# A change to a kernel

A Trainium2 kernel in Tile for eight cores. Each change is traced through the code before it is run; then its result is given, and at the end why.

## The inputs

From the reference program:

~~~python
D_MODEL = 1024
BATCH = 1
SEQ = 512
DEPTH = 2
N_MIXERS = 2
N_A = (DEPTH + 1) // 2
N_B = DEPTH // 2
HG_EXPAND = 128
HG_HEADS = D_MODEL // 128
HG_FDIM = HG_HEADS * HG_EXPAND
HG_VDIM = D_MODEL // HG_HEADS
HG_CHUNK = 64
FOX_HEAD_DIM = 64
FOX_HEADS = D_MODEL // FOX_HEAD_DIM
FOX_BLOCK = 128
D_FF = 4 * D_MODEL
N_MOD = 6
EPS = 1e-6
kernel_name = "hybrid_hgrn2_fox_adaln_block"
_drawn_inputs = setup_float32
def setup_float32(seed: int = 0) -> dict:
    key = jax.random.key(0)
    ks = jax.random.split(key, 20)
    D, F = D_MODEL, HG_FDIM
    nrm = jax.random.normal
    return {
        "x": nrm(ks[0], (BATCH, SEQ, D), jnp.float32),
        "c": nrm(ks[1], (BATCH, D), jnp.float32),
        "w_mod": nrm(ks[2], (DEPTH, D, N_MOD * D), jnp.float32) * (0.5 * D ** -0.5),
        "b_mod": nrm(ks[3], (DEPTH, N_MOD * D), jnp.float32) * 0.02,
        "norm1_w": 1.0 + 0.05 * nrm(ks[4], (DEPTH, D), jnp.float32),
        "norm2_w": 1.0 + 0.05 * nrm(ks[5], (DEPTH, D), jnp.float32),
        "hg_w_in": nrm(ks[6], (N_A, D, 2 * F + 2 * D), jnp.float32) * D ** -0.5,
        "hg_w_out": nrm(ks[7], (N_A, D, D), jnp.float32) * D ** -0.5,
        "hg_lb": 0.5 * nrm(ks[8], (DEPTH + 1, F), jnp.float32),
        "hg_gn_w": 1.0 + 0.05 * nrm(ks[9], (N_A, HG_VDIM), jnp.float32),
        "fox_w_in": nrm(ks[10], (N_B, D, 4 * D + FOX_HEADS), jnp.float32) * D ** -0.5,
        "fox_b_f": jax.random.uniform(ks[11], (N_B, FOX_HEADS), jnp.float32, 1.0, 4.0),
        "fox_qn_w": 1.0 + 0.05 * nrm(ks[12], (N_B, FOX_HEAD_DIM), jnp.float32),
        "fox_kn_w": 1.0 + 0.05 * nrm(ks[13], (N_B, FOX_HEAD_DIM), jnp.float32),
        "fox_w_out": nrm(ks[14], (N_B, D, D), jnp.float32) * D ** -0.5,
        "mlp_w1": nrm(ks[15], (DEPTH, D, D_FF), jnp.float32) * D ** -0.5,
        "mlp_w2": nrm(ks[16], (DEPTH, D_FF, D), jnp.float32) * D_FF ** -0.5,
        "final_w": 1.0 + 0.05 * nrm(ks[17], (D,), jnp.float32),
    }
def setup_float32(seed=0):
    import zlib
    import numpy as np
    out = dict(_drawn_inputs(seed))
    spreads = {}
    factors = {'norm1_w': 3.949,
     'hg_lb': 8.0,
     'hg_gn_w': 4.854,
     'fox_qn_w': 21.494,
     'fox_kn_w': 8.0,
     'norm2_w': 4.5}
    for name, (base, spread) in spreads.items():
        noise = np.random.default_rng([zlib.crc32(name.encode()), seed]).standard_normal(out[name].shape)
        drawn = base * np.exp(spread * noise) if base else spread * noise
        out[name] = __import__('jax').numpy.asarray(drawn.astype(out[name].dtype))
    for name, factor in factors.items():
        out[name] = (out[name] * factor).astype(out[name].dtype)
    return out
def setup_inputs():
    return {k: jnp.asarray(v).astype(jnp.bfloat16) for k, v in setup_float32(0).items()}
~~~

## The kernel

This version passes the check below. Parts that the changes do not touch are left out, as marked.

~~~python
import numpy as np
import concourse.bass as bass
from concourse import mybir
AF = mybir.ActivationFunctionType
ALU = mybir.AluOpType
AX = mybir.AxisListType
BF = mybir.dt.bfloat16
F32 = mybir.dt.float32
G = [list(range(8))]
R8 = ("core_a", "core_b", "hbm")
EPS = 1e-6
D, S = 1024, 512
NH = 2
N = S // NH
NB = N // 128
# ... lines 16 to 45 left out
def kernel(tc, ins, outs):
# ... lines 47 to 49 left out
    with es:
        cp = es.enter_context(tc.tile_pool(name="cp", bufs=1))
        wk = es.enter_context(tc.tile_pool(name="wk", bufs=2))
        pp = es.enter_context(tc.tile_pool(name="pp", bufs=1, space=bass.MemoryType.PSUM))
        ET = mybir.EngineType
        with tc.manual_schedule(engines={ET.PE, ET.Activation, ET.DVE, ET.Pool, ET.SP}):
            _body(tc, nc, ins, outs, cp, wk, pp)
def _body(tc, nc, ins, outs, cp, wk, pp):
    import ml_dtypes
    C = _consts()
    V, SC, PE, PL = nc.vector, nc.scalar, nc.tensor, nc.gpsimd
    ctr = [0]
    def nm(p):
        ctr[0] += 1
        return f"{p}_{ctr[0]}"
    def sb(shape, dt=F32, name="t"):
        return cp.tile(shape, dt, name=nm(name))
    def wt(shape, dt=F32, tag="t", bufs=2):
        return wk.tile(shape, dt, name=nm(tag), tag=tag, bufs=bufs)
# ... lines 69 to 77 stand in the diff
    late = np.concatenate([C["causal"], C["bd"], C["sel"], C["tri"]], 1).astype(ml_dtypes.bfloat16)
    early_d = nc.inline_tensor(early, name="consts_early")
    late_d = nc.inline_tensor(late, name="consts_late")
    oneh_d = nc.inline_tensor(np.repeat(np.eye(8, dtype=np.float32)[:, None, :], 128, 1), name="onehot8")
    def ld(out, in_):
        nc.sync.dma_start(out=out, in_=in_)
    def gate(ap):
        V.memset(ap, 0.0)
    c_col = sb([128, 1], BF, "c_col")
    ld(c_col[:], ins["c"][:, :].rearrange("o p -> p o"))
    xtok = sb([128, 4, 128], BF, "xtok")
    nc.scalar.dma_start(out=xtok[:], in_=ins["x"][0].rearrange("(p b) d -> p b d", b=4))
    cst = sb([128, early.shape[1]], BF, "cst")
    ld(cst[:], early_d[:, :])
    identb = cst[:, 0:128]
    maskb = cst[:, 128:320].rearrange("p (l m) -> p l m", l=6)
    wmod = [sb([128, 6144], BF, "wmod") for _ in range(2)]
    ld(wmod[0][:, 0:2048], ins["w_mod"][0][:, 0:2048])
    pid_sp = nc.sync.partition_id()
    hw = wt([128, 8, 512], BF, "hw1", 1)
    hwd = ins["hg_w_in"][0].rearrange("(k p) c -> p k c", p=128)
    def load_hw(i):
# ... lines 100 to 113 stand in the diff
    pwr = sb([128, 4], F32, "pwr")
    V.memset(pwr[:], -0.5)
    onesf = sb([128, 128], F32, "onesf")
    PL.memset(onesf[:], 1.0)
    nf = sb([6, S], BF, "nf")
    AT = sb([128, 4, 128], BF, "AT")
    PL.memset(AT[:], 0.0)
    th = sb([128, 1], F32, "cth")
    SC.activation(th[:], c_col[:], AF.Tanh, scale=0.5)
    ch = sb([128, 1], F32, "ch")
    V.tensor_scalar(ch[:], th[:], 0.5, 0.5, op0=ALU.mult, op1=ALU.add)
    cact = sb([128, 1], BF, "cact")
    V.tensor_mul(cact[:], ch[:], c_col[:])
    p = pso()
    for b in range(4):
        PE.matmul(p[:, b * 128:(b + 1) * 128], lhsT=xtok[:, b, :], rhs=identb, start=True, stop=True)
    xown = sb([128, S], F32, "xown")
# ... lines 131 to 136 stand in the diff
    xT = wt([128, 8, S], BF, "xf", 1)
    coll = {}
    def open_exchanges(which, tiles):
        if "cm" in coll:
            coll["cm"].__exit__(None, None, None)
        if which is None:
            return
        coll["tiles"] = tiles
        coll["cm"] = tc.collective(replica_groups=G, shared_outs=[t[:] for t in tiles.values()], sems=len(tiles), stream="x")
        coll["cc"] = coll["cm"].__enter__()
        coll["sem"] = dict(zip(tiles, coll["cc"].sems))
    def send(key, src, a2a=False):
        cc, dst, sem = coll["cc"], coll["tiles"][key], coll["sem"][key]
        if a2a:
            inc = cc.remote_dma_broadcast_einops(dst[:], src, remote_sem=sem, rearrange="R p S f -> S p R f")
        else:
            inc = cc.remote_dma_broadcast_einops(dst[:], src, remote_sem=sem, repeat="R p f -> S p R f")
        cc.wait_inc(sem, inc, acquire=[dst[:]])
# ... lines 155 to 161 left out
        "mod0b": sb([128, 8, 32], F32, "mevery"), "o0": big("exA"), "o1": big("exA"), "x0": big("exA"), "x1": big("exA"),
# ... lines 163 to 171 left out
    def mod_send(key, l, a, b):
        n = b - a
        p = pss()
        for m in range(a, b):
            PE.matmul(p[:, m - a:m - a + 1], lhsT=wmod[l][:, m * 128:(m + 1) * 128], rhs=cact[:], start=True, stop=True)
        mine = sb([128, n], F32, "mmine")
        V.tensor_copy(mine[:], p[:, 0:n])
        return send(key, mine[:])
# ... lines 180 to 183 left out
    mev = mod_send("mod0a", 0, 0, 16)
    gate(hw[0:1, 0, 384:385])
    load_hw(3)
    gate(hw[0:1, 0, 256:257])
    load_hw(2)
    ld(wmod[0][:, 2048:6144], ins["w_mod"][0][:, 2048:6144])
    oneh = sb([128, 8], F32, "oneh")
    ld(oneh[:], oneh_d[bass.ds(pid_sp, 1), :, :].rearrange("o p k -> (o p) k"))
    rows2 = sb([11, 128], BF, "rows2")
    ld(rows2[0:8, :], ins["final_w"][:].rearrange("(k p) -> k p", p=128))
    ld(rows2[8:9, :], ins["hg_gn_w"][:, :])
    ld(rows2[9:10, :].rearrange("o (t d) -> o t d", t=2), ins["fox_qn_w"][:, :].unsqueeze(1).to_broadcast([1, 2, 64]))
    ld(rows2[10:11, :].rearrange("o (t d) -> o t d", t=2), ins["fox_kn_w"][:, :].unsqueeze(1).to_broadcast([1, 2, 64]))
    ho = sb([128, 8, 128], BF, "ho")
    ld(ho[:], ins["hg_w_out"][0].rearrange("(k p) c -> p k c", p=128))
    w1 = [sb([128, 8, 512], BF, "w1")]
    w2 = [sb([128, 4, 1024], BF, "w2") for _ in range(2)]
    ld(w1[0][:], ins["mlp_w1"][0].rearrange("(k p) c -> p k c", p=128))
    ld(w2[0][:], ins["mlp_w2"][0].rearrange("(k p) c -> p k c", p=128))
    p = pss()
# ... lines 204 to 235 stand in the diff
        V.tensor_reduce(dst, tmp[:], axis=AX.X, op=ALU.add)
    def split_cols(rc, nb):
        hl = wt([128, 2, nb], BF, f"hl{nb}")
# ... lines 239 to 250 stand in the diff
        var = wt([128, nb], F32, f"var{nb}")
        V.tensor_scalar(var[:], ss[:], 1.0 / D, EPS, op0=ALU.mult, op1=ALU.add)
        r = wt([128, nb], F32, f"rs{nb}")
        PL.tensor_tensor(r[:], var[:], pwr[:, 0:nb], op=ALU.pow)
        sd = wt([128, nb], BF, f"sd{nb}")
        V.tensor_mul(sd[:], var[:], r[:])
        hl = split_cols(r[:], nb)
# ... lines 258 to 269 stand in the diff
    st0a = stats_a(xsse, 4)
    mod_recv(0, 0, 16, mev)
    A1 = sb([128, 8], F32, "A1")
    V.tensor_scalar(A1[:], mod[0][:, 8:16], 1.0, None, op0=ALU.add)
    V.tensor_mul(A1[:], A1[:], n1w[0])
    shb = {}
    def make_sh(l, i):
        t = sb([128, 8], BF, "shb")
        V.tensor_copy(t[:], mod[l][:, 24 * i:24 * i + 8])
        shb[l, i] = t
    for k in range(8):
        if k % 4 == 3:
            SC.activation(xT[:, k, :], xT[:, k, :], AF.Copy, scale=A1[:, k:k + 1])
        else:
            V.tensor_scalar(xT[:, k, :], xT[:, k, :], A1[:, k:k + 1], None, op0=ALU.mult)
        if k == 1:
            make_sh(0, 0)
    def bias_cols(sh, w, chunks, ncol):
        p = pss()
        for m in chunks:
            mw = min(128, ncol - m * 128)
            for k in range(8):
                PE.matmul(p[0:mw, m:m + 1], lhsT=w[:, k, m * 128:m * 128 + mw], rhs=sh[:, k:k + 1], start=(k == 0), stop=(k == 7))
        bc = sb([128, 5], BF, "bcol")
        lo, hi = chunks[0], min(chunks[-1] + 1, 4)
        V.tensor_copy(bc[:, lo:hi], p[:, lo:hi])
        if chunks[-1] == 4:
            V.tensor_copy(bc[0:ncol - 512, 4:5], p[0:ncol - 512, 4:5])
        return bc
    def bias_rows(bc, r, chunks, ncol):
        p = pss()
        for m in chunks:
            if m < 4:
                PE.matmul(p[0:1, m * 128:(m + 1) * 128], lhsT=bc[:, m:m + 1], rhs=identb, start=True, stop=True)
        lo, hi = chunks[0] * 128, min(chunks[-1] + 1, 4) * 128
        SC.activation(r[:, lo:hi], p[0:1, lo:hi], AF.Copy)
        if chunks[-1] == 4:
            mw = ncol - 512
            p = pss()
            PE.matmul(p[0:1, 0:mw], lhsT=bc[0:mw, 4:5], rhs=identb[0:mw, 0:mw], start=True, stop=True)
            V.tensor_copy(r[:, 512:ncol], p[0:1, 0:mw])
    def mm8(p, w, c0, cn, xa):
        for k in range(8):
            PE.matmul(p, lhsT=w[:, k, c0:c0 + cn], rhs=xa[:, k, :], start=(k == 0), stop=False)
    def r1(p, c0, cn, brow, std_row):
        PE.matmul(p, lhsT=brow[0:1, c0:c0 + cn], rhs=std_row[:], start=False, stop=True)
    def mm8_tok(p, w, c0, cn, xa, b):
        for k in range(8):
            PE.matmul(p, lhsT=xa[:, k, b * 128:(b + 1) * 128], rhs=w[:, k, c0:c0 + cn], start=(k == 0), stop=False)
    def r1_tok(p, c0, cn, brow, std_row, b):
        PE.matmul(p, lhsT=std_row[:, b * 128:(b + 1) * 128], rhs=brow[0:1, c0:c0 + cn], start=False, stop=True)
    xa = xT
    bc0 = bias_cols(shb[0, 0], hw, [0, 1], 512)
    pf = psb()
    mm8(pf[:], hw, 0, 128, xa)
    st = stats_b(st0a, 4)
# ... lines 326 to 342 stand in the diff
    V.tensor_scalar(KLs[0][:], zf[:], kb[:], ka[:], op0=ALU.mult, op1=ALU.add)
    tots = [T]
    for lev in range(1, 8):
        nt = wt([128, S >> lev], F32, f"tot{lev}", 1)
        t3 = tots[-1][:].rearrange("p (n two) -> p n two", two=2)
        PL.tensor_mul(nt[:], t3[:, :, 0], t3[:, :, 1])
# ... lines 349 to 368 stand in the diff
                bias_rows(bc1, hbrow, [2, 3], 512)
            r1_tok(pv[:, (b % 2) * 128:(b % 2 + 1) * 128], 384, 128, hbrow, std_row, b)
# ... lines 371 to 381 stand in the diff
            blk, i = g // 4, g % 4
            o_ = (blk % 2) * 192 + lev * 32
            PE.matmul(pa[blk // 2][32 * i:32 * i + 32, o_:o_ + 32], lhsT=k[:, g * 32:(g + 1) * 32], rhs=q[:, g * 32:(g + 1) * 32], start=True, stop=True, tile_position=(0, 32 * i))
# ... lines 385 to 402 stand in the diff
                PE.matmul(p67[64 * (g % 2):64 * (g % 2) + 32, o_:o_ + 32], lhsT=KL[:, g * 64:g * 64 + 32], rhs=QR[:, g * 64 + 32:g * 64 + 64], start=True, stop=True, tile_position=(0, 64 * (g % 2)))
        else:
# ... lines 405 to 432 stand in the diff
        V.tensor_mul(am[:, 2 * i:2 * i + 2, :, :], pa[i][:, 0:384].rearrange("p (b l t) -> p b l t", b=2, l=6), maskb.unsqueeze(1).to_broadcast([128, 2, 6, 32]))
        with nc.allow_low_precision(reason="one level is nonzero per entry"):
            V.tensor_reduce(a32[:, 2 * i:2 * i + 2, :], am[:, 2 * i:2 * i + 2, :, :].rearrange("p b l t -> p b t l"), axis=AX.X, op=ALU.add)
# ... lines 436 to 447 stand in the diff
    V.tensor_copy(cols2[:], p[:, 0:11])
    gnh = sb([128, 1], F32, "gnh")
    V.tensor_scalar(gnh[:], cols2[:, 8:9], 0.5, None, op0=ALU.mult)
# ... lines 451 to 494 stand in the diff
    cst2 = sb([128, late.shape[1]], BF, "cst2")
    bfbc = sb([128, 2], BF, "bfbc")
    fwd = ins["fox_w_in"][0].rearrange("(k p) c -> p k c", p=128)
    w1.append(wt([128, 8, 512], BF, "hw1", 1))
    causb = cst2[:, 0:128]
    bdb = cst2[:, 128:256]
    selb = cst2[:, 256:512].rearrange("p (h m) -> p h m", h=2)
    trib = cst2[:, 512:640]
    def load_wmod1(i):
        gate(wmod[1][0:1, i * 3072:i * 3072 + 1])
        ld(wmod[1][:, i * 3072:(i + 1) * 3072], ins["w_mod"][1][:, i * 3072:(i + 1) * 3072])
    def load_fw(i):
        sec = (0, 1, 3, 2)[i]
        gate(fw[0:1, 0, i * 128:i * 128 + 1])
        ld(fw[:, :, i * 128:(i + 1) * 128], fwd[:, :, bass.ds(pid_sp * 128 + sec * 1024, 128)])
    def load_fz():
        gate(fw[0:1, 0, 512:513])
# ... lines 512 to 514 left out
    def load_fo():
        gate(fo[0:1, 0, 0:1])
        ld(fo[:], ins["fox_w_out"][0].rearrange("(k p) c -> p k c", p=128))
# ... lines 518 to 520 left out
    def load_w2(i):
        gate(w2[1][0:1, 2 * i, 0:1])
        ld(w2[1][:, 2 * i:2 * i + 2, :], ins["mlp_w2"][1].rearrange("(k p) c -> p k c", p=128)[:, 2 * i:2 * i + 2, :])
# ... lines 524 to 543 left out
    def sumsq(x, h):
        sq = wt([128, N], BF, "sq")
# ... lines 546 to 553 left out
    def send_x(h, A):
        x = xres[h]
        xa = wt([128, N], BF, "xa")
# ... lines 557 to 559 left out
    def send_final(h):
        x = xres[h]
        xa = wt([128, N], BF, "xa")
# ... lines 563 to 570 left out
    def outproj(h, w, g, A):
        p = pso()
        for k in range(8):
            PE.matmul(p[:, 0:N], lhsT=w[:, k, :], rhs=o[h][:, k, :], start=(k == 0), stop=(k == 7))
        xn = wt([128, N], F32, "xn", 2)
        V.scalar_tensor_tensor(xn[:], p[:, 0:N], g, xres[h], op0=ALU.mult, op1=ALU.add)
        xres[h] = xn[:]
        yield from send_x(h, A)
    def mlpsum(h, A):
        p = pso()
        for k in range(8):
            PE.matmul(p[:, 0:N], lhsT=identb, rhs=recvs[h][:, k, :], start=(k == 0), stop=(k == 7))
        y = wt([128, N], F32, "tf")
        V.tensor_mul(y[:], p[:, 0:N], gr2s[h][:])
        xn = wt([128, N], F32, "xn2", 2)
        V.tensor_add(xn[:], y[:], xres[h])
        xres[h] = xn[:]
        yield from (send_final(h) if A is None else send_x(h, A))
# ... lines 589 to 610 stand in the diff
        yield
        part = wt([128, 8, N], BF, "part", 1)
        for m in range(8):
            p = psb()
            for k in range(4):
                PE.matmul(p[:, 0:N], lhsT=w2[l][:, k, m * 128:(m + 1) * 128], rhs=a2[:, k, :], start=(k == 0), stop=(k == 3))
            if m % 2 == 0:
# ... lines 618 to 624 stand in the diff
    vF = sb([128, S // 128, 128], BF, "vF")
    nl = sb([128, 4, 2], F32, "nl")
    trif = sb([128, 128], F32, "trif")
    def qk_sq(p):
        sq = wt([128, N], BF, "osq")
        SC.activation(sq[:], p[:, 0:N], AF.Square)
        return sq
    def qk_norm(p, sq, varrow, wcol, dst):
        pm = pss()
        PE.matmul(pm[:, 0:N], lhsT=bdb, rhs=sq[:], start=True, stop=False)
        PE.matmul(pm[:, 0:N], lhsT=epsrow[:], rhs=varrow[:], start=False, stop=True)
        ms = wt([128, N], F32, "ms")
        SC.activation(ms[:], pm[:, 0:N], AF.Ln)
# ... lines 638 to 658 stand in the diff
        az = wt([128, NB, 2], F32, "az")
# ... lines 660 to 680 stand in the diff
            for i in range(qb + 1):
                PE.matmul(pF[:, 2 * b:2 * b + 2], lhsT=(trif if i == qb else onesf)[:], rhs=nl[:, i, :], start=(i == 0), stop=(i == qb))
        Fc = wt([128, NB, 2], F32, "Fc")
        V.tensor_copy(Fc[:], pF[:, 0:2 * NB].rearrange("p (b h) -> p b h", h=2))
        spl = wt([128, NB, 6], BF, "spl")
        for i in range(3):
            V.tensor_copy(spl[:, :, 2 * i:2 * i + 2], Fc[:])
# ... lines 688 to 757 stand in the diff
        V.tensor_reduce(ss[:], sse[h][:].rearrange("p r b -> p b r"), axis=AX.X, op=ALU.add)
        var = wt([128, NB], F32, "fvar")
        V.tensor_scalar(var[:], ss[:], 1.0 / D, EPS, op0=ALU.mult, op1=ALU.add)
        r = wt([128, NB], F32, "fr")
        PL.tensor_tensor(r[:], var[:], pwr[:, 0:NB], op=ALU.pow)
        ev = xe[h][:].rearrange("p r (b f) -> p b r f", b=NB)
        for b in range(NB):
            ot = wt([128, 8, 128], BF, "ot")
            if b == 0:
                V.tensor_scalar(ot[:], ev[:, b, :, :], r[:, b:b + 1], None, op0=ALU.mult)
            else:
# ... lines 769 to 862 stand in the diff
~~~

## The check

Each version is built for the chip and then run in the instruction-level simulator with its race detector on. The run must end, and the outputs must be finite and agree with the reference within bounds. A version can fail by a data race, a semaphore race, a deadlock, NaN or inf, wrong values, a read of memory that it has not written, or a refusal by the build. The simulator fills memory that was never written with NaN and refuses most reads of bytes that still belong to an earlier tile. Tile gives a tile its slot at its first write; tiles of one tag take their slots in the order in which the code first writes them, while other ready work may be reordered; a deadlock over slots is found when the kernel is built.

## Change 1, to the kernel above

~~~diff
--- before.py
+++ after.py
@@ -69,9 +69,11 @@
     def ps(tag="mm", bufs=4, shape=(128, 512), dt=F32):
         return pp.tile(list(shape), dt, name=nm(tag), tag=tag, bufs=bufs)
     def psb():
-        return ps("mm", 4)
+        return ps("mm", 3)
+    def psa():
+        return ps("at", 2)
     def pss():
-        return ps("sm", 2)
+        return ps("sm", 1)
     def pso():
         return ps("o", 2)
     early = np.concatenate([C["eye"], C["masks"]], 1).astype(ml_dtypes.bfloat16)
@@ -100,14 +102,11 @@
         sec = (1, 0, 3, 2)[i]
         ld(hw[:, :, i * 128:(i + 1) * 128], hwd[:, :, bass.ds(pid_sp * 128 + sec * 1024, 128)])
     load_hw(0)
-    load_hw(1)
     rows = sb([128, 128], BF, "rows")
-    ld(rows[0:96, :], ins["b_mod"][:, :].rearrange("l (k p) -> (l k) p", p=128))
-    ld(rows[96:112, :], ins["norm1_w"][:, :].rearrange("l (k p) -> (l k) p", p=128))
-    ld(rows[112:128, :], ins["norm2_w"][:, :].rearrange("l (k p) -> (l k) p", p=128))
-    lrow = sb([3, 128], BF, "lrow")
-    ld(lrow[:], ins["hg_lb"][:, :])
-    onesb = sb([128, 128], BF, "onesb")
+    nc.scalar.dma_start(out=rows[0:96, :], in_=ins["b_mod"][:, :].rearrange("l (k p) -> (l k) p", p=128))
+    nc.scalar.dma_start(out=rows[96:112, :], in_=ins["norm1_w"][:, :].rearrange("l (k p) -> (l k) p", p=128))
+    nc.scalar.dma_start(out=rows[112:128, :], in_=ins["norm2_w"][:, :].rearrange("l (k p) -> (l k) p", p=128))
+    onesb = sb([128, 512], BF, "onesb")
     V.memset(onesb[:], 1.0)
     epsrow = sb([1, 128], BF, "epsrow")
     V.memset(epsrow[:], EPS)
@@ -131,6 +130,10 @@
     pview = p[:].rearrange("p (b t) -> p t b", b=4)
     xb = sb([128, S], BF, "xb")
     V.tensor_copy(xb[:].rearrange("p (t b) -> p t b", b=4), pview)
+    gate(hw[0:1, 0, 128:129])
+    load_hw(1)
+    lrow = sb([3, 128], BF, "lrow")
+    ld(lrow[:], ins["hg_lb"][:, :])
     xsq = sb([128, S], BF, "xsq")
     SC.activation(xsq[:], xb[:], AF.Square)
     SC.activation(xown[:], xb[:], AF.Copy)
@@ -204,32 +207,12 @@
     PE.matmul(p[:, 0:128], lhsT=rows[:], rhs=identb, start=True, stop=True)
     cols = sb([128, 128], F32, "cols")
     V.tensor_copy(cols[:], p[:, 0:128])
-    p = pss()
-    PE.matmul(p[:, 0:3], lhsT=lrow[:], rhs=identb[0:3, 0:3], start=True, stop=True)
-    lcol = sb([128, 3], F32, "lcol")
-    V.tensor_copy(lcol[:], p[:, 0:3])
     bmod = [cols[:, 0:48], cols[:, 48:96]]
     n1w = [cols[:, 96:104], cols[:, 104:112]]
     n2w = [cols[:, 112:120], cols[:, 120:128]]
-    lbm = sb([128, 1], F32, "lbm")
-    V.tensor_reduce(lbm[:], lcol[:], axis=AX.X, op=ALU.max, negate=True)
-    lbe = sb([128, 3], F32, "lbe")
-    lbs = sb([128, 1], F32, "lbs")
-    SC.activation(lbe[:], lcol[:], AF.Exp, bias=lbm[:], accum_out=lbs[:])
-    lbr = sb([128, 1], F32, "lbr")
-    V.reciprocal(lbr[:], lbs[:])
-    lb = sb([128, 1], F32, "lb")
-    V.tensor_mul(lb[:], lbe[:, 0:1], lbr[:])
-    oml = sb([128, 1], F32, "oml")
-    V.tensor_scalar(oml[:], lb[:], -1.0, 1.0, op0=ALU.mult, op1=ALU.add)
-    fb = sb([128, 1], F32, "fb")
-    V.tensor_scalar(fb[:], oml[:], 0.5, None, op0=ALU.mult)
-    fa = sb([128, 1], F32, "fa")
-    V.tensor_add(fa[:], lb[:], fb[:])
-    ka = sb([128, 1], F32, "ka")
-    V.tensor_scalar(ka[:], oml[:], 0.25, None, op0=ALU.mult)
-    kb = sb([128, 1], F32, "kb")
-    V.tensor_scalar(kb[:], oml[:], -0.25, None, op0=ALU.mult)
+    p = pso()
+    for i in range(8):
+        PE.matmul(p[:], lhsT=onesb[:, 0:128], rhs=onesb[:], start=True, stop=True)
     def own(dst, src, k):
         tmp = sb([128, k, 8], F32, "owntmp")
         V.tensor_mul(tmp[:], src.rearrange("p (m k) -> p m k", k=8), oneh[:].unsqueeze(1).to_broadcast([128, k, 8]))
@@ -239,12 +222,10 @@
         V.tensor_copy(hl[:, 0, :], rc)
         V.tensor_sub(hl[:, 1, :], rc, hl[:, 0, :])
         return hl
-    def bcast_cols(hl, nb):
-        p2 = pss()
+    def bcast_cols(p2, hl, nb):
         for b in range(nb):
             for i in range(2):
                 PE.matmul(p2[:, b * 128:(b + 1) * 128], lhsT=hl[:, i, b:b + 1].to_broadcast([128, 128]), rhs=identb, start=(i == 0), stop=(i == 1))
-        return p2
     def stats_a(sse, nb=NB):
         ss = wt([128, nb], F32, f"ss{nb}")
         V.tensor_reduce(ss[:], sse[:].rearrange("p r b -> p b r"), axis=AX.X, op=ALU.add)
@@ -258,12 +239,13 @@
         return r, sd, hl
     def stats_b(a, nb=NB):
         r, sd, hl = a
-        p = pss()
+        p = pss() if nb == 2 else pso()
         for b in range(nb):
             PE.matmul(p[0:1, b * 128:(b + 1) * 128], lhsT=sd[:, b:b + 1], rhs=identb, start=True, stop=True)
         std_row = wt([1, nb * 128], BF, f"std_row{nb}")
         V.tensor_copy(std_row[:], p[0:1, 0:nb * 128])
-        p2 = bcast_cols(hl, nb)
+        p2 = p[:, 256:512] if nb == 2 else pso()[:]
+        bcast_cols(p2, hl, nb)
         r_bc = wt([128, nb * 128], F32, f"r_bc{nb}", 1 if nb == 4 else 2)
         SC.activation(r_bc[:], p2[:, 0:nb * 128], AF.Copy)
         return dict(r=r[:], std_row=std_row, r_bc=r_bc)
@@ -326,17 +308,36 @@
     r_bc, std_row, r = st["r_bc"], st["std_row"], st["r"]
     hbrow = sb([1, 512], BF, "brow")
     bias_rows(bc0, hbrow, [0, 1], 512)
-    pq = psb()
-    mm8(pq[:], hw, 128, 128, xa)
     r1(pf[:], 0, 128, hbrow, std_row)
-    r1(pq[:], 128, 128, hbrow, std_row)
     zf = sb([128, S], F32, "zf4")
     V.tensor_mul(zf[:], pf[:], r_bc[:])
     SC.activation(zf[:], zf[:], AF.Tanh, scale=0.5)
-    zq = wt([128, S], BF, "zq4", 1)
-    V.tensor_mul(zq[:], pq[:], r_bc[:])
-    tq = wt([128, S], BF, "tq4", 1)
-    SC.activation(tq[:], zq[:], AF.Tanh, scale=0.5)
+    p = pss()
+    PE.matmul(p[:, 0:3], lhsT=lrow[:], rhs=identb[0:3, 0:3], start=True, stop=True)
+    lcol = sb([128, 3], F32, "lcol")
+    V.tensor_copy(lcol[:], p[:, 0:3])
+    lbm = sb([128, 1], F32, "lbm")
+    V.tensor_reduce(lbm[:], lcol[:], axis=AX.X, op=ALU.max, negate=True)
+    lbe = sb([128, 3], F32, "lbe")
+    lbs = sb([128, 1], F32, "lbs")
+    SC.activation(lbe[:], lcol[:], AF.Exp, bias=lbm[:], accum_out=lbs[:])
+    lbr = sb([128, 1], F32, "lbr")
+    V.reciprocal(lbr[:], lbs[:])
+    lb = sb([128, 1], F32, "lb")
+    V.tensor_mul(lb[:], lbe[:, 0:1], lbr[:])
+    oml = sb([128, 1], F32, "oml")
+    V.tensor_scalar(oml[:], lb[:], -1.0, 1.0, op0=ALU.mult, op1=ALU.add)
+    fb = sb([128, 1], F32, "fb")
+    V.tensor_scalar(fb[:], oml[:], 0.5, None, op0=ALU.mult)
+    fa = sb([128, 1], F32, "fa")
+    V.tensor_add(fa[:], lb[:], fb[:])
+    ka = sb([128, 1], F32, "ka")
+    V.tensor_scalar(ka[:], oml[:], 0.25, None, op0=ALU.mult)
+    kb = sb([128, 1], F32, "kb")
+    V.tensor_scalar(kb[:], oml[:], -0.25, None, op0=ALU.mult)
+    pq = psb()
+    mm8(pq[:], hw, 128, 128, xa)
+    r1(pq[:], 128, 128, hbrow, std_row)
     T = sb([128, S], F32, "T4")
     V.tensor_scalar(T[:], zf[:], fb[:], fa[:], op0=ALU.mult, op1=ALU.add)
     KLs = [wt([128, S], BF, "KL4", 8)]
@@ -349,20 +350,30 @@
         tots.append(nt)
     def tview(t, b_):
         return t[:].rearrange("p (n two b) -> p n two b", two=2, b=b_)
-    def klev(lev):
+    def grow(src, lev, side, tag, bufs):
         b_ = 1 << (lev - 1)
         n2 = S // (2 * b_)
         t3 = tots[lev - 1][:].rearrange("p (n two) -> p n two", two=2)
-        KL = KLs[-1]
-        nK = wt([128, S], BF, "KL4", 8)
-        PL.tensor_mul(tview(nK, b_)[:, :, 0, :], tview(KL, b_)[:, :, 0, :], t3[:, :, 1:2].to_broadcast([128, n2, b_]))
-        SC.activation(tview(nK, b_)[:, :, 1, :], tview(KL, b_)[:, :, 1, :], AF.Copy)
-        KLs.append(nK)
+        dst = wt([128, S], BF, tag, bufs)
+        V.tensor_mul(tview(dst, b_)[:, :, side, :], tview(src, b_)[:, :, side, :], t3[:, :, 1 - side:2 - side].to_broadcast([128, n2, b_]))
+        SC.activation(tview(dst, b_)[:, :, 1 - side, :], tview(src, b_)[:, :, 1 - side, :], AF.Copy)
+        return dst
+    def klev():
+        lev = len(KLs)
+        if lev < 8:
+            KLs.append(grow(KLs[-1], lev, 0, "KL4", 8))
+    klev()
     bc1 = bias_cols(shb[0, 0], hw, [2, 3], 512)
+    zq = wt([128, S], BF, "zq4", 1)
+    V.tensor_mul(zq[:], pq[:], r_bc[:])
+    tq = wt([128, S], BF, "tq4", 1)
+    SC.activation(tq[:], zq[:], AF.Tanh, scale=0.5)
+    klev()
+    klev()
     v = sb([128, 4, 128], BF, "v4")
     pvs = []
     for i in range(2):
-        pv = psb()
+        pv = psa()
         for b in range(2 * i, 2 * i + 2):
             mm8_tok(pv[:, (b % 2) * 128:(b % 2 + 1) * 128], hw, 384, 128, xa, b)
             if b == 0:
@@ -371,11 +382,9 @@
         pvs.append(pv)
     QR = wt([128, S], BF, "QR4", 3)
     V.scalar_tensor_tensor(QR[:], tq[:], 1.0, zq[:], op0=ALU.add, op1=ALU.mult)
-    klev(1)
     q2 = wt([128, S], BF, "QR4", 3)
     V.tensor_mul(q2[:], QR[:], T[:])
-    klev(2)
-    klev(3)
+    mev = mod_send("mod0b", 0, 16, 48)
     pa = [psb() for _ in range(2)]
     def diag(lev, q, k):
         for g in range(16):
@@ -385,18 +394,18 @@
     diag(0, QR, KLs[0])
     QR = q2
     p67 = pso()
+    pg = psb()
     for lev in range(1, 8):
-        b_ = 1 << (lev - 1)
-        n2 = S // (2 * b_)
-        if lev + 3 < 8:
-            klev(lev + 3)
+        nQ = grow(QR, lev, 1, "QR4", 3)
+        klev()
         KL = KLs[lev - 1]
-        t3 = tots[lev - 1][:].rearrange("p (n two) -> p n two", two=2)
-        nQ = wt([128, S], BF, "QR4", 3)
-        V.tensor_mul(tview(nQ, b_)[:, :, 1, :], tview(QR, b_)[:, :, 1, :], t3[:, :, 0:1].to_broadcast([128, n2, b_]))
-        SC.activation(tview(nQ, b_)[:, :, 0, :], tview(QR, b_)[:, :, 0, :], AF.Copy)
         if lev <= 5:
             diag(lev, QR, KL)
+            if lev <= 4:
+                for k in range(2 * lev - 2, 2 * lev):
+                    PE.matmul(pg[:], lhsT=hw[:, k, 256:384], rhs=xa[:, k, :], start=(k == 0), stop=False)
+            else:
+                r1(pg[:], 256, 128, hbrow, std_row)
         elif lev == 6:
             for g in range(8):
                 o_ = (g // 2) * 32
@@ -405,28 +414,23 @@
             for g in range(4):
                 PE.matmul(p67[0:64, 128 + g * 64:192 + g * 64], lhsT=KL[:, g * 128:g * 128 + 64], rhs=QR[:, g * 128 + 64:g * 128 + 128], start=True, stop=True)
         QR = nQ
-        if lev <= 2:
-            for b in range(2 * lev - 2, 2 * lev):
-                SC.activation(v[:, b, :], pvs[lev - 1][:, (b % 2) * 128:(b % 2 + 1) * 128], AF.Copy, scale=r[:, b:b + 1])
+        if lev in (3, 4):
+            for b in range(2 * lev - 6, 2 * lev - 4):
+                SC.activation(v[:, b, :], pvs[lev - 3][:, (b % 2) * 128:(b % 2 + 1) * 128], AF.Copy, scale=r[:, b:b + 1])
     KL = KLs[7]
     tot = tots[7]
     bl = lambda t, i: t[:, i * 128:(i + 1) * 128]
     px = pso()
     for i in range(2):
         PE.matmul(bl(px, i), lhsT=bl(KL, 2 * i), rhs=bl(QR, 2 * i + 1), start=True, stop=True)
-    k0 = sb([128, 128], BF, "k0")
-    PL.tensor_scalar(k0[:], bl(KL, 0), tot[:, 1:2], None, op0=ALU.mult)
     q3 = sb([128, 128], BF, "q3")
     V.tensor_scalar(q3[:], bl(QR, 3), tot[:, 2:3], None, op0=ALU.mult)
-    ph = psb()
+    k0 = sb([128, 128], BF, "k0")
+    V.tensor_scalar(k0[:], bl(KL, 0), tot[:, 1:2], None, op0=ALU.mult)
+    ph = psa()
     for i, kk in enumerate((k0[:], bl(KL, 1))):
         for j, qq in enumerate((bl(QR, 2), q3[:])):
             PE.matmul(bl(ph, 2 * i + j), lhsT=kk, rhs=qq, start=True, stop=True)
-    for i in range(2):
-        SC.activation(AT[64 * i:64 * i + 32, :, 64 * i + 32:64 * i + 64], p67[64 * i:64 * i + 32, 0:128].rearrange("p (b t) -> p b t", b=4), AF.Copy)
-    SC.activation(AT[0:64, :, 64:128], p67[0:64, 128:384].rearrange("p (b t) -> p b t", b=4), AF.Copy)
-    x01 = sb([128, 2, 128], BF, "x01")
-    SC.activation(x01[:], px[:, 0:256].rearrange("p (i t) -> p i t", i=2), AF.Copy)
     am = sb([128, 4, 6, 32], F32, "am")
     a32 = sb([128, 4, 32], BF, "a32")
     for i in range(2):
@@ -436,12 +440,35 @@
         for j in range(4):
             sl = slice(32 * j, 32 * j + 32)
             (V if j % 2 else PL).tensor_copy(AT[sl, 2 * i:2 * i + 2, sl], a32[sl, 2 * i:2 * i + 2, :])
+    for i in range(2):
+        SC.activation(AT[64 * i:64 * i + 32, :, 64 * i + 32:64 * i + 64], p67[64 * i:64 * i + 32, 0:128].rearrange("p (b t) -> p b t", b=4), AF.Copy)
+    SC.activation(AT[0:64, :, 64:128], p67[0:64, 128:384].rearrange("p (b t) -> p b t", b=4), AF.Copy)
+    x01 = sb([128, 2, 128], BF, "x01")
+    SC.activation(x01[:], px[:, 0:256].rearrange("p (i t) -> p i t", i=2), AF.Copy)
     xh = sb([128, 2, 256], BF, "xh")
     SC.activation(xh[:], ph[:].rearrange("p (i t) -> p i t", i=2), AF.Copy)
-    pg = psb()
-    mm8(pg[:], hw, 256, 128, xa)
-    r1(pg[:], 256, 128, hbrow, std_row)
-    mev = mod_send("mod0b", 0, 16, 48)
+    zg = sb([128, S], BF, "zg4")
+    V.tensor_mul(zg[:], pg[:], r_bc[:])
+    tg = sb([128, S], BF, "tg4")
+    SC.activation(tg[:], zg[:], AF.Tanh, scale=0.5)
+    po = pso()
+    for blk in range(4):
+        mm = [(v[:, blk, :], AT[:, blk, :])]
+        if blk % 2 == 1:
+            mm.append((v[:, blk - 1, :], x01[:, blk // 2, :]))
+        if blk >= 2:
+            mm += [(v[:, i, :], xh[:, i, (blk - 2) * 128:(blk - 1) * 128]) for i in range(2)]
+        for i, (l_, r_) in enumerate(mm):
+            PE.matmul(bl(po, blk), lhsT=l_, rhs=r_, start=(i == 0), stop=(i == len(mm) - 1))
+    sq = wt([128, S], BF, "osq4", 1)
+    SC.activation(sq[:], po[:], AF.Square)
+    pm = pss()
+    for b in range(4):
+        PE.matmul(pm[:, b:b + 1], lhsT=bl(sq, b), rhs=onesb[:, 0:1], start=True, stop=True)
+    ms = wt([128, 4], F32, "oms")
+    V.tensor_scalar(ms[:], pm[:, 0:4], 1.0 / 128.0, EPS, op0=ALU.mult, op1=ALU.add)
+    rso = wt([128, 4], F32, "rso")
+    PL.tensor_tensor(rso[:], ms[:], pwr[:], op=ALU.pow)
     p = pss()
     PE.matmul(p[:, 0:11], lhsT=rows2[:], rhs=identb[0:11, 0:11], start=True, stop=True)
     cols2 = sb([128, 11], F32, "cols2")
@@ -451,44 +478,18 @@
     qncol = sb([128, 1], F32, "qncol")
     V.tensor_scalar(qncol[:], cols2[:, 9:10], 0.125, None, op0=ALU.mult)
     kncol = cols2[:, 10:11]
-    zg = sb([128, S], BF, "zg4")
-    V.tensor_mul(zg[:], pg[:], r_bc[:])
-    tg = sb([128, S], BF, "tg4")
-    SC.activation(tg[:], zg[:], AF.Tanh, scale=0.5)
-    pos, rsos = [], []
+    gatet = sb([128, S], BF, "gate4")
+    V.scalar_tensor_tensor(gatet[:], tg[:], 1.0, zg[:], op0=ALU.add, op1=ALU.mult)
+    o = [None] * NH
+    hl = split_cols(rso[:], 4)
+    pb = psa()
+    bcast_cols(pb, hl, 4)
     for h in range(NH):
-        po = pso()
-        for b in range(2):
-            blk = 2 * h + b
-            mm = [(v[:, blk, :], AT[:, blk, :])]
-            if b == 1:
-                mm.append((v[:, 2 * h, :], x01[:, h, :]))
-            if h == 1:
-                mm += [(v[:, i, :], xh[:, i, b * 128:(b + 1) * 128]) for i in range(2)]
-            for i, (l_, r_) in enumerate(mm):
-                PE.matmul(po[:, b * 128:(b + 1) * 128], lhsT=l_, rhs=r_, start=(i == 0), stop=(i == len(mm) - 1))
-        pos.append(po)
-    gatet = sb([128, S], BF, "gate4")
-    o = [None] * NH
-    hls = []
-    for h in range(NH):
-        sq = wt([128, N], BF, "osq")
-        SC.activation(sq[:], pos[h][:, 0:N], AF.Square)
-        pm = pss()
-        for b in range(NB):
-            PE.matmul(pm[:, b:b + 1], lhsT=sq[:, b * 128:(b + 1) * 128], rhs=onesb[:, 0:1], start=True, stop=True)
-        ms = wt([128, NB], F32, "oms")
-        V.tensor_scalar(ms[:], pm[:, 0:NB], 1.0 / 128.0, EPS, op0=ALU.mult, op1=ALU.add)
-        rso = wt([128, NB], F32, "rso")
-        PL.tensor_tensor(rso[:], ms[:], pwr[:, 0:NB], op=ALU.pow)
-        V.scalar_tensor_tensor(gatet[:, h * N:(h + 1) * N], tg[:, h * N:(h + 1) * N], 1.0, zg[:, h * N:(h + 1) * N], op0=ALU.add, op1=ALU.mult)
-        rsos.append(rso)
-    for h in range(NH):
-        pb = bcast_cols(split_cols(rsos[h][:], NB), NB)
+        sl = slice(h * N, (h + 1) * N)
         gg = wt([128, N], F32, "gg")
-        V.scalar_tensor_tensor(gg[:], pb[:, 0:N], gnh[:], gatet[:, h * N:(h + 1) * N], op0=ALU.mult, op1=ALU.mult)
+        V.scalar_tensor_tensor(gg[:], pb[:, sl], gnh[:], gatet[:, sl], op0=ALU.mult, op1=ALU.mult)
         o2 = wt([128, N], BF, "o2")
-        V.tensor_mul(o2[:], pos[h][:, 0:N], gg[:])
+        V.tensor_mul(o2[:], po[:, sl], gg[:])
         o[h] = send(f"o{h}", o2[:])
     fw = wt([128, 8, 514], BF, "xf", 1)
     fo = sb([128, 8, 128], BF, "fo")
@@ -589,22 +590,23 @@
     def mlp(h, l, brow, g):
         xa = xe[h]
         sta = stats_a(sse[h])
-        pl = [psb() for m in range(4)]
-        for m in range(2):
-            mm8(pl[m][:, 0:N], w1[l], m * 128, 128, xa)
-        st = stats_b(sta)
-        yield
         a2 = wt([128, 4, N], BF, "a2")
         def act(m):
             r1(pl[m][:, 0:N], m * 128, 128, brow, st["std_row"])
-            ar = wt([128, N], BF, "zq")
+            ar = wt([128, N], BF, "ar")
             SC.activation(ar[:], pl[m][:, 0:N], AF.Relu)
             V.tensor_mul(a2[:, m, :], ar[:], ar[:])
-        mm8(pl[2][:, 0:N], w1[l], 256, 128, xa)
-        act(0)
-        act(1)
+        pl = []
+        for m in range(3):
+            pl.append(psb())
+            mm8(pl[m][:, 0:N], w1[l], m * 128, 128, xa)
+            if m == 1:
+                st = stats_b(sta)
+            yield
+        for m in range(3):
+            act(m)
+        pl.append(psb())
         mm8(pl[3][:, 0:N], w1[l], 384, 128, xa)
-        act(2)
         act(3)
         gr2s[h] = wt([128, N], F32, "T0")
         V.scalar_tensor_tensor(gr2s[h][:], st["r_bc"][:], g, st["r_bc"][:], op0=ALU.mult, op1=ALU.mult)
@@ -618,7 +620,7 @@
                 V.tensor_copy(part[:, m, :], p[:, 0:N])
             else:
                 SC.activation(part[:, m, :], p[:, 0:N], AF.Copy)
-            if m == 3:
+            if m % 2 == 1 and m < 7:
                 yield
         recvs[h] = send(f"a{h}", part[:], True)
     kT = sb([128, S], BF, "kT")
@@ -638,21 +640,29 @@
         rs = wt([128, N], F32, "rsf")
         SC.activation(rs[:], ms[:], AF.Exp, scale=-0.5)
         V.scalar_tensor_tensor(dst, p[:, 0:N], wcol, rs[:], op0=ALU.mult, op1=ALU.mult)
-    def fox(h, brow):
+    qns, sgs = [None] * NH, [None] * NH
+    def fox_proj(h, brow):
         xa = xe[h]
         t0 = h * N
         sta = stats_a(sse[h])
-        pk, pq, pv = psb(), psb(), psb()
+        pv = psb()
+        for b in range(NB):
+            for k in range(8):
+                PE.matmul(pv[:, b * 130:b * 130 + 130], lhsT=xa[:, k, b * 128:(b + 1) * 128], rhs=fw[:, k, 384:514], start=(b == 0 and k == 0), stop=False)
+        yield
+        pk = psb()
         mm8(pk[:, 0:N], fw, 128, 128, xa)
+        st = stats_b(sta)
+        r_bc, std_row, r = st["r_bc"], st["std_row"], st["r"]
+        varrow = wt([1, N], BF, "varrow")
+        V.tensor_mul(varrow[:], std_row[:], std_row[:])
+        yield
+        pq = psb()
         mm8(pq[:, 0:N], fw, 0, 128, xa)
         for b in range(NB):
-            mm8_tok(pv[:, b * 130:b * 130 + 130], fw, 384, 130, xa, b)
-            if b == 0:
-                st = stats_b(sta)
-                r_bc, std_row, r = st["r_bc"], st["std_row"], st["r"]
-                varrow = wt([1, N], BF, "varrow")
-                V.tensor_mul(varrow[:], std_row[:], std_row[:])
-            r1_tok(pv[:, b * 130:b * 130 + 130], 384, 130, brow, std_row, b)
+            PE.matmul(pv[:, b * 130:b * 130 + 130], lhsT=std_row[:, b * 128:(b + 1) * 128], rhs=brow[0:1, 384:514], start=False, stop=(b == NB - 1))
+        r1(pk[:, 0:N], 128, 128, brow, std_row)
+        r1(pq[:, 0:N], 0, 128, brow, std_row)
         zz = wt([128, NB, 2], F32, "zz")
         for b in range(NB):
             V.scalar_tensor_tensor(zz[:, b, :], pv[:, b * 130 + 128:b * 130 + 130], r[:, b:b + 1], bfbc[:], op0=ALU.mult, op1=ALU.add)
@@ -660,21 +670,13 @@
         V.scalar_tensor_tensor(az[:], zz[:], -1.0, zz[:], op0=ALU.mult, op1=ALU.max)
         SC.activation(az[:], az[:], AF.Exp, scale=-1.0)
         SC.activation(az[:], az[:], AF.Ln, bias=1.0)
-        r1(pk[:, 0:N], 128, 128, brow, std_row)
         sqk = qk_sq(pk)
-        r1(pq[:, 0:N], 0, 128, brow, std_row)
         sqq = qk_sq(pq)
         V.tensor_scalar(zz[:], zz[:], 0.0, None, op0=ALU.min)
         V.tensor_sub(nl[:, h * NB:(h + 1) * NB, :], az[:], zz[:])
         for b in range(NB):
             SC.activation(vF[:, h * NB + b, :], pv[:, b * 130:b * 130 + 128], AF.Copy, scale=r[:, b:b + 1])
         yield
-        pg = psb()
-        mm8(pg[:, 0:N], fw, 256, 128, xa)
-        r1(pg[:, 0:N], 256, 128, brow, std_row)
-        qk_norm(pk, sqk, varrow, kncol, kT[:, t0:t0 + N])
-        qn = wt([128, N], BF, "qn")
-        qk_norm(pq, sqq, varrow, qncol[:], qn[:])
         pF = pss()
         for b in range(NB):
             qb = h * NB + b
@@ -688,70 +690,92 @@
             if i < 2:
                 V.tensor_sub(Fc[:], Fc[:], spl[:, :, 2 * i:2 * i + 2])
         yield
+        qk_norm(pk, sqk, varrow, kncol, kT[:, t0:t0 + N])
+        qns[h] = wt([128, N], BF, "qn")
+        qk_norm(pq, sqq, varrow, qncol[:], qns[h][:])
+        yield
+        pg = psb()
+        mm8(pg[:, 0:N], fw, 256, 128, xa)
+        r1(pg[:, 0:N], 256, 128, brow, std_row)
         pF = pss()
         for b in range(NB):
             PE.matmul(pF[0:6, b * 128:(b + 1) * 128], lhsT=spl[:, b, :], rhs=identb, start=True, stop=True)
         V.tensor_copy(nf[:, t0:t0 + N], pF[0:6, 0:N])
-        po = pso()
-        tiles = [(b, hd) for b in range(NB) for hd in range(2)]
-        S_, X_ = {}, {}
-        def score(i):
-            b, hd = tiles[i]
-            L = (h * NB + b + 1) * 128
-            sl = slice(64 * hd, 64 * hd + 64)
-            p = psb()
-            PE.matmul(p[:, 0:L], lhsT=qn[sl, b * 128:(b + 1) * 128], rhs=kT[sl, 0:L], start=True, stop=False)
-            PE.matmul(p[:, 0:L], lhsT=selb[0:6, hd, :], rhs=nf[0:6, 0:L], start=False, stop=False)
-            PE.matmul(p[:, L - 128:L], lhsT=identb, rhs=causb, start=False, stop=True)
-            nmx = wt([128, 1], F32, "nmx")
-            V.tensor_reduce(nmx[:], p[:, 0:L], axis=AX.X, op=ALU.max, negate=True)
-            pr = wt([128, S], BF, "pr", 3)
-            ls = wt([128, 1], F32, "ls")
-            SC.activation(pr[:, 0:L], p[:, 0:L], AF.Exp, bias=nmx[:], accum_out=ls[:])
-            S_[i] = (pr, ls)
-        def probs(i):
-            b, hd = tiles[i]
-            qb = h * NB + b
-            L = (qb + 1) * 128
-            pr, ls = S_[i]
-            rl = wt([128, 1], F32, "rl")
-            V.reciprocal(rl[:], ls[:])
-            dg = wt([128, 128], BF, "dg")
-            V.tensor_scalar(dg[:], identb, rl[:], None, op0=ALU.mult)
-            pt = psb()
-            for kb_ in range(qb + 1):
-                PE.matmul(pt[:, kb_ * 128:(kb_ + 1) * 128], lhsT=pr[:, kb_ * 128:(kb_ + 1) * 128], rhs=dg[:], start=True, stop=True)
-            pT = wt([128, S], BF, "pT", 3)
-            SC.activation(pT[:, 0:L], pt[:, 0:L], AF.Copy)
-            X_[i] = pT
-        def outp(i):
-            b, hd = tiles[i]
-            qb = h * NB + b
-            sl = slice(64 * hd, 64 * hd + 64)
-            for kb_ in range(qb + 1):
-                PE.matmul(po[sl, b * 128:(b + 1) * 128], lhsT=vF[:, kb_, sl], rhs=X_[i][:, kb_ * 128:(kb_ + 1) * 128], start=(kb_ == 0), stop=(kb_ == qb))
-        score(0)
-        score(1)
-        probs(0)
+        yield
         zg = wt([128, N], F32, "zf")
         V.tensor_mul(zg[:], pg[:, 0:N], r_bc[:])
         SC.activation(zg[:], zg[:], AF.Exp, scale=-1.0)
-        score(2)
-        probs(1)
         V.tensor_scalar(zg[:], zg[:], 1e15, 1.0, op0=ALU.min, op1=ALU.add)
-        outp(0)
-        score(3)
         SC.activation(zg[:], zg[:], AF.Ln)
-        probs(2)
-        outp(1)
-        sg = wt([128, N], BF, "gate")
-        SC.activation(sg[:], zg[:], AF.Exp, scale=-1.0)
+        sgs[h] = wt([128, N], BF, "gate")
+        SC.activation(sgs[h][:], zg[:], AF.Exp, scale=-1.0)
+    def fox_attn(h):
+        qn = qns[h]
+        po = pso()
+        if h == 0:
+            tiles = [[(b, 0), (b, 1)] for b in range(NB)]
+        else:
+            tiles = [[(b, hd)] for b in range(NB) for hd in range(2)]
+        S_, X_ = {}, {}
+        def dims(i):
+            n = len(tiles[i])
+            b = tiles[i][0][0]
+            return n, b, h * NB + b, (h * NB + b + 1) * 128
+        def score(i):
+            n, b, qb, L = dims(i)
+            p = psa()
+            for j, (_, hd) in enumerate(tiles[i]):
+                sl = slice(64 * hd, 64 * hd + 64)
+                pj = p[:, j * L:(j + 1) * L]
+                PE.matmul(pj, lhsT=qn[sl, b * 128:(b + 1) * 128], rhs=kT[sl, 0:L], start=True, stop=False)
+                PE.matmul(pj, lhsT=selb[0:6, hd, :], rhs=nf[0:6, 0:L], start=False, stop=False)
+                PE.matmul(p[:, j * L + L - 128:(j + 1) * L], lhsT=identb, rhs=causb, start=False, stop=True)
+            nmx = wt([128, 2], F32, "nmx", 3)
+            V.tensor_reduce(nmx[:, 0:n], p[:, 0:n * L].rearrange("p (j l) -> p j l", j=n), axis=AX.X, op=ALU.max, negate=True)
+            pr = wt([128, S], BF, "pr", 3)
+            ls = wt([128, 2], F32, "ls", 3)
+            for j in range(n):
+                SC.activation(pr[:, j * L:(j + 1) * L], p[:, j * L:(j + 1) * L], AF.Exp, bias=nmx[:, j:j + 1], accum_out=ls[:, j:j + 1])
+            S_[i] = (pr, ls)
+        def probs(i):
+            n, b, qb, L = dims(i)
+            pr, ls = S_[i]
+            rl = wt([128, 2], F32, "rl", 3)
+            V.reciprocal(rl[:, 0:n], ls[:, 0:n])
+            pt = psa()
+            for j in range(n):
+                dg = wt([128, 128], BF, "dg", 4)
+                V.tensor_scalar(dg[:], identb, rl[:, j:j + 1], None, op0=ALU.mult)
+                for kb_ in range(qb + 1):
+                    c0 = j * L + kb_ * 128
+                    PE.matmul(pt[:, c0:c0 + 128], lhsT=pr[:, c0:c0 + 128], rhs=dg[:], start=True, stop=True)
+            pT = wt([128, S], BF, "pT", 3)
+            SC.activation(pT[:, 0:n * L], pt[:, 0:n * L], AF.Copy)
+            X_[i] = pT
+        def outp(i):
+            n, b, qb, L = dims(i)
+            for j, (_, hd) in enumerate(tiles[i]):
+                sl = slice(64 * hd, 64 * hd + 64)
+                for kb_ in range(qb + 1):
+                    c0 = j * L + kb_ * 128
+                    PE.matmul(po[sl, b * 128:(b + 1) * 128], lhsT=vF[:, kb_, sl], rhs=X_[i][:, c0:c0 + 128], start=(kb_ == 0), stop=(kb_ == qb))
+        score(0)
         yield
-        probs(3)
-        outp(2)
-        outp(3)
+        score(1)
+        yield
+        nt = len(tiles)
+        for i in range(nt):
+            probs(i)
+            yield
+            if i + 2 < nt:
+                score(i + 2)
+                yield
+            if i >= 1:
+                outp(i - 1)
+                yield
+        outp(nt - 1)
         og = wt([128, N], BF, "o2")
-        V.tensor_mul(og[:], po[:, 0:N], sg[:])
+        V.tensor_mul(og[:], po[:, 0:N], sgs[h][:])
         o[h] = send(f"o{h}", og[:])
     def final(h):
         ss = wt([128, NB], F32, "ss2")
@@ -769,94 +793,110 @@
                 SC.activation(ot[:], ev[:, b, :, :], AF.Copy, scale=r[:, b:b + 1])
             t0 = h * N + b * 128
             nc.sync.dma_start(out=outs[0][0, t0:t0 + 128, :], in_=ot[:].rearrange("p r f -> p (r f)"))
-    def step(*gens):
-        for g in gens:
-            next(g, None)
+    def step(g, n=1):
+        for _ in range(n):
+            if next(g, 0) == 0:
+                return False
+        return True
+    def run(g):
+        while step(g):
+            pass
     op = [outproj(h, ho, modo[0][:, 2:3], Aown[0, 1][:]) for h in range(NH)]
     mbrow = [sb([1, 512], BF, "brow") for _ in range(2)]
     A4 = [0, 1, 2, 3]
     step(op[0])
+    step(op[1])
     bc = bias_cols(shb[0, 1], w1[0], A4, 512)
-    step(op[1], op[0])
+    run(op[0])
+    run(op[1])
     bias_rows(bc, mbrow[0], A4, 512)
     load_wmod1(0)
-    step(op[1])
     open_exchanges("B", {"a0": big("exB"), "x0": big("exB"), "a1": big("exB"), "x1": big("exB"), "t0": small(), "t1": small(),
                          "mod1": sb([128, 8, 48], F32, "mevery")})
     m0 = mlp(0, 0, mbrow[0], modo[0][:, 5:6])
-    step(m0)
+    step(m0, 2)
     load_wmod1(1)
-    step(m0)
+    step(m0, 2)
     load_fw(1)
-    step(m0)
+    step(m0, 2)
     load_fw(0)
-    step(m0)
+    run(m0)
     m1 = mlp(1, 0, mbrow[0], modo[0][:, 5:6])
-    step(m1)
+    step(m1, 1)
     load_fw(3)
     load_fz()
+    step(m1, 1)
     mev = mod_send("mod1", 1, 0, 48)
-    step(m1)
+    step(m1, 2)
     mod_recv(1, 0, 48, mev)
     own(modo[1][:], mod[1][:], 6)
     make_A(1, 0, own_nw[:, 1:2])
     make_A(1, 1, own_nw[:, 3:4])
     make_sh(1, 0)
     make_sh(1, 1)
+    load_fw(2)
     s0 = mlpsum(0, Aown[1, 0][:])
     step(s0)
-    load_fw(2)
-    step(m1)
-    step(s0)
-    step(m1)
+    step(m1, 1)
+    run(s0)
+    run(m1)
     V.tensor_copy(trif[:], trib)
     SC.preload_act_table_set("natural_log_exp_and_others")
-    bc = bias_cols(shb[1, 0], fw, [0, 1, 2, 3, 4], 514)
+    A5 = [0, 1, 2, 3, 4]
+    bc = bias_cols(shb[1, 0], fw, A5, 514)
     fbrow = sb([1, 514], BF, "browf")
-    bias_rows(bc, fbrow, [0, 1, 2, 3, 4], 514)
-    f0 = fox(0, fbrow)
+    bias_rows(bc, fbrow, A5, 514)
+    f0 = fox_proj(0, fbrow)
     s1 = mlpsum(1, Aown[1, 0][:])
+    step(f0, 3)
+    load_fo()
+    step(s1)
     step(f0)
-    step(s1)
-    load_fo()
-    step(f0)
-    step(s1)
+    run(s1)
+    run(f0)
     open_exchanges("C", {"o0": big("exA"), "o1": big("exA"), "x0": big("exA"), "x1": big("exA"), "t0": small(), "t1": small()})
+    a0 = fox_attn(0)
+    f1 = fox_proj(1, fbrow)
+    step(a0, 2)
     load_w1(0)
-    step(f0)
+    while step(f1):
+        if not step(a0):
+            break
+    run(a0)
     load_w1(1)
-    step(f0)
+    run(f1)
+    load_w2(0)
+    bc = bias_cols(shb[1, 1], w1[1], A4, 512)
+    bias_rows(bc, mbrow[1], A4, 512)
+    a1 = fox_attn(1)
     op = [outproj(h, fo, modo[1][:, 2:3], Aown[1, 1][:]) for h in range(NH)]
-    f1 = fox(1, fbrow)
-    step(f1)
-    load_w2(0)
-    step(op[0])
-    step(f1)
+    step(a1, 2)
     load_w2(1)
     step(op[0])
-    bc = bias_cols(shb[1, 1], w1[1], A4, 512)
-    bias_rows(bc, mbrow[1], A4, 512)
-    step(f1)
-    step(f1)
+    step(a1, 2)
+    run(op[0])
+    step(a1, 2)
     m0 = mlp(0, 1, mbrow[1], modo[1][:, 5:6])
-    step(m0)
-    step(m0)
+    n = 0
+    while step(a1):
+        if n < 4:
+            step(m0)
+        n += 1
+    step(m0, 2)
     step(op[1])
     step(m0)
-    step(op[1])
+    run(op[1])
     open_exchanges("D", {"a0": big("exB"), "a1": big("exB"), "x0": big("exB"), "x1": big("exB"), "t0": small(), "t1": small()})
-    step(m0)
+    run(m0)
     m1 = mlp(1, 1, mbrow[1], modo[1][:, 5:6])
-    step(m1)
-    step(m1)
+    step(m1, 4)
     s0 = mlpsum(0, None)
     step(s0)
     step(m1)
-    step(s0)
-    step(m1)
+    run(s0)
+    run(m1)
     final(0)
     s1 = mlpsum(1, None)
-    step(s1)
-    step(s1)
+    run(s1)
     final(1)
     open_exchanges(None, None)
~~~

### Trace

1. Hunks in order.
 - PSUM tags: "mm" 4 to 3, new "at" 2, "sm" 2 to 1, "o" stays at 2.
 - Prologue: `rows` loads move to the ACT queue. `load_hw(1)` and `lrow` move behind a gate. `onesb` becomes 512 wide.
 - Lower-bound chain (`lrow` to `kb`) moves after `zf`. Eight warm-up matmuls go into an unread "o" tile.
 - `bcast_cols` takes its output. `stats_b` uses one "sm" tile (nb 2) or two "o" tiles (nb 4).
 - `klev`/`grow` on VectorE; `pvs`, `ph`, `pb` on "at"; `pg` built inside the level loop; `mod0b` sent earlier.
 - Four-block `po`, `sq`, `rso`, one `pb`.
 - `mlp`, `fox_proj`, `fox_attn` get new yields, and the driver order is rewritten.

2. PSUM total: 3 + 2 + 1 + 2 = 8 tiles, each [128,512] fp32 = 2 KiB, one bank. The Trainium skill's PSUM page gives eight banks, so this fits exactly.

3. Prologue. `gate(hw[0:1, 0, 128:129])` is a memset inside the columns that `load_hw(1)` then overwrites, so the DMA lands last by the write-after-write dependency. `rows` and `lrow` are written before their transposes. `fb`, `fa`, `ka`, `kb` are all assigned before `T` and `KLs[0]` read them. `onesb` is memset whole, so the warm-up reads defined bytes. Printed readers use `onesb[:, 0:1]` or, in the warm-up, `[:, 0:128]` and `onesb[:]`; `sumsq` is partly left out.

4. "mm" in the first half: pf takes slot 0, pq 1, pa[0] 2, pa[1] 0, pg 1. pa[1] needs the `zf` multiply and pg needs the `zq` multiply; both stand earlier on VectorE. pg accumulates k = 0,1 at lev 1, 2,3 at lev 2, 4,5 at lev 3, 6,7 at lev 4, and `r1` closes it at lev 5. `hbrow` columns 256:512 were written by `bias_rows(bc1, hbrow, [2, 3], 512)` during `pvs[0]`. This place holds.

5. `grow`. Side 0 multiplies by `t3[:, :, 1:2]`, side 1 by `t3[:, :, 0:1]`, the same as the two removed bodies. Three `klev` calls give KLs[1..3]; lev 1 adds index 4, lev 4 adds index 7, and then the guard stops. That is eight tiles in eight slots.
 Can "QR4" with 3 slots jam, with nQ written before `diag(lev)`? At lev 2, nQ is the fourth tile and takes the slot of the first QR, whose last reader is diag(0). At lev 7 it takes the slot read by `diag(5, ...)`. Each reader is already issued.

6. "at" and "o". pvs[0] and pvs[1] are drained at lev 3 and 4, before ph is written after the loop; pb follows. For "o": warm-up, `stats_b` p and p2, p67, px, po. po needs p67, and both p67 evacuations precede the po matmuls. po's operands match the old ones: block 1 adds x01[0], block 3 adds x01[1], blocks 2 and 3 add xh at (blk-2)*128. `gnh` is ready before `gg`, which has one PSUM input.

7. "sm" with one slot. `bias_cols`, `bias_rows`, `mod_send`, `qk_norm` and both pF tiles each evacuate before the next tile is written in the printed code. `stats_b` nb 2 puts the row in columns 0:256 and the broadcast in 256:512 of one bank.
 Does the VectorE read of `std_row` collide with the TensorE write beside it? The PSUM page says different engines must stay apart per bank and quadrant; both accesses belong to one tile, and Tile serialises same-bank pairs within a tensor. The later `start=True` clears bits, not the finished row data.
 Whether `send_x` holds an "sm" tile across its yield is in lines left out. The new `step(op[0])`, `step(op[1])` would matter only then.

8. `fox_proj` pv. Only (b=0, k=0) carries start; block 1's first matmul has start=False on columns 130:260. The PSUM page says `first_mm` clears the bits of the whole bank on the written quadrants, so block 1 overwrites at k=0 and adds from k=1. The later bias matmuls add to both blocks, and nothing restarts the bank between. Block 0 ends with stop=False; the page says `last_mm` has no effect, and the kernel's score already leaves columns below L-128 without a stop. Numbers hold.
 Slots: pv, pk, pq fill "mm"; pg needs pv, whose `vF` reads come before the third yield.

9. `mlp`. pl[0..2] fill "mm"; pl[3] waits on the relu of act(0), issued before it. `st` is set at m = 1, before any `act`. There are 7 yields: three in the projection, one, then m = 1, 3, 5.
 Could m0 of layer 1 send a0 before exchange "D" opens? a1 has 2+2+3+2+2 = 11 yields; 6 steps run first, so the loop succeeds 5 times and m0 steps 4 times. Two more and one more make 7, which stops at the m = 5 yield. The send lies in the eighth resume, after "D" opens. It closes with none to spare.

10. `fox_attn`. h = 0 packs two heads: L = 128 or 256, so j*L+L ends at 512 at most. The second head's `start` comes after the first head's causal matmul. "at" order is score 0, score 1, probs 0, then probs 1 for h = 0 and score 2 for h = 1, and each reuse follows its exp or copy. pr 3, dg 4 and nmx 3 cover the live tiles. a0 has 5 yields; the f1 loop breaks when a0 ends, and `run(f1)` finishes before a1 reads kT and nf above 256. f1 writes only columns 256:512 while a0 reads below that. `sgs[0]` and `qns[0]` come from `run(f0)`.

11. Exchanges. op finishes x0 and x1 before "B"; s1 sends x1 before "C"; a0 sends o0 after "C"; op[1] finishes before "D". `load_w2` and `load_w1` precede their readers. SBUF growth is a few KiB at most.

12. Weighing. No printed line gives a certain fault. The riskiest new access is pv's block 1 without start, closed by `start=(b == 0 and k == 0)` clearing the whole bank. The residue is the single "sm" slot across the hidden `send_x` yield, a possible slot deadlock. The forecast is a pass.

Verdict before the run: it passes the check (chance of passing: 77 in 100).

### Result

The version failed with a data race.

~~~text
concourse.bass_interp.WorkerRaceCondition: Worker process crashed during simulation: 1 (exit code 1), 3 (exit code 1), 4 (exit code 1), 5 (exit code 1), 6 (exit code 1), 7 (exit code 1), 8 (exit code 1)
Worker 1 raised bass_rust.PsumBankConflict: PSUM bank conflict (core 0): PE WRITE(at_304_1451) and the earlier PE WRITE(at_304_1451) both use PSUM bank 6, partitions 0-31, and nothing orders them: the earlier instruction is PE instruction #1381 and engine PE is only synchronized with PE instructions through #1379. PSUM collision: two Tensor Engine matmuls from different row tiles (stationary operands at SBUF partitions 0 and 64, tiling mode 64x128) write the same PSUM bank quadrant (partitions 0-127 and 0-127) without ordering. The PE array runs different row tiles of one tiling mode concurren [cut]
Prior Instruction I-1452 :  PE Matmult out=[dt.float32@at_304_1451_set:[[512, 128], [1, 128]]] in=[dt.bfloat16@kT_158_759_set:[[512, 64], [1, 128]], dt.bfloat16@qn_289_1412_set:[[256, 64], [1, 128]]] start_tensor_calc=True stop_tensor_calc=False tile_size=(64, 128) tile_position=(0, 0) ldweights=False  layer=timed_kernel
Current Instruction I-1455 :  PE Matmult out=[dt.float32@at_304_1451_set+128:[[512, 128], [1, 128]]] in=[dt.bfloat16@kT_158_759_set+32768:[[512, 64], [1, 128]], dt.bfloat16@qn_289_1412_set+16384:[[256, 64], [1, 128]]] start_tensor_calc=True stop_tensor_calc=False tile_size=(64, 128) tile_position=(64, 0) ldweights=False  layer=timed_kernel
Prior Instruction Traceback:
File "kernel.py", line 56, in kernel
_body(tc, nc, ins, outs, cp, wk, pp)
File "kernel.py", line 860, in _body
step(a0, 2)
File "kernel.py", line 798, in step
if next(g, 0) == 0:
File "kernel.py", line 762,
~~~

## Why change 1 failed

Another version passed the same check. Against the failing version:

~~~diff
--- before.py
+++ after.py
@@ -712,10 +712,7 @@
     def fox_attn(h):
         qn = qns[h]
         po = pso()
-        if h == 0:
-            tiles = [[(b, 0), (b, 1)] for b in range(NB)]
-        else:
-            tiles = [[(b, hd)] for b in range(NB) for hd in range(2)]
+        tiles = [[(b, hd)] for b in range(NB) for hd in range(2)]
         S_, X_ = {}, {}
         def dims(i):
             n = len(tiles[i])
~~~

In `fox_attn(0)` the new list `tiles = [[(b, 0), (b, 1)] for b in range(NB)]` makes `score` put both heads into one tile from `psa()`, head j at `p[:, j * L:(j + 1) * L]`. For b = 0, L is 128, so the heads take columns 0:128 and 128:256 of one bank.

The first matmul of each head contracts over `sl = slice(64 * hd, 64 * hd + 64)`. Head 0's operands start at SBUF partition 0, head 1's at 64, which are two row tiles of mode 64x128. I-1452 (`tile_position=(0, 0)`) and I-1455 (`(64, 0)`, output `+128`) both write all partitions of bank 6 with no semaphore between them.

The deciding rule is on the PSUM page and in the message: different row tiles of one tiling mode may not write one bank and quadrant at once, and software must order them.

The repair's single line `tiles = [[(b, hd)] for b in range(NB) for hd in range(2)]` gives each head its own `psa()` tile, hence its own bank. That cures the fault.

On trn2 the PSUM page reports, for two TensorE writes from different row tiles of one tiling mode into one bank and quadrant, error 1004 at four or more fp32 columns per matmul, and silently wrong sums at one or two; whether that happens here, where the `selb` matmul and the `identb` matmul stand between the two, is not shown. This kernel was not run on one.

The trace in hindsight. Step 10 went wrong. It checked the packed tile only for width ("j*L+L ends at 512 at most") and for `start` order ("The second head's `start` comes after the first head's causal matmul"). It took program order on TensorE as enough and never asked which SBUF partitions the operands start at.

The printed `qn[sl, b * 128:(b + 1) * 128]` and `kT[sl, 0:L]`, with `sl` at 0 or 64, sit beside a single `p` for both heads. Before the change each `score(i)` drew its own `psb()`, so the two row tiles never wrote one PSUM tile. Two row tiles writing one bank are the exception to the bank safety that Tile gives.

Step 7 relied on Tile serialising same-bank pairs; that holds for two different engines, as it was used there, but not for two row tiles of TensorE.

Step 12 was false where it said that no printed line gives a certain fault: the packed `pj` matmuls in `score` do. It named pv's start flags as the riskiest new access, and those were not what failed. The slot deadlock it left as residue did not appear: this version built and ran to the conflict.

To carry over. When a change packs several matmul outputs into one PSUM tile, compare the start partitions of their SBUF operands: partial-row matmuls from different row tiles of one tiling mode writing one bank and quadrant need ordering that Tile's queue order does not give.
